# A change to a kernel

A Trainium2 kernel in raw Bass. Each change is traced through the code before it is run; then its result is given, and at the end why.

## The inputs

From the reference program:

~~~python
D_MODEL = 1024
BATCH = 1
SEQ = 1024
DEPTH = 1
RET_HEADS = 4
RET_DK = 128
RET_DV = 256
RET_CHUNK = 128
NSA_HEADS = 8
NSA_KV_GROUPS = 2
NSA_GROUP_HEADS = NSA_HEADS // NSA_KV_GROUPS
NSA_DK = 64
CMP_BLOCK = 32
CMP_STRIDE = 16
CMP_HIDDEN = 256
SEL_BLOCK = 64
SEL_TOPK = 8
WINDOW = 512
D_FF = 2816
CONV_W = 3
EPS = 1e-6
NEG = -1e30
FORCE = 1e9
IN_SIZES = (RET_HEADS * RET_DK, RET_HEADS * RET_DK, RET_HEADS * RET_DV, RET_HEADS * RET_DV,
            NSA_HEADS * NSA_DK,
            NSA_KV_GROUPS * NSA_DK, NSA_KV_GROUPS * NSA_DK, NSA_KV_GROUPS * NSA_DK,
            NSA_KV_GROUPS * NSA_DK, NSA_KV_GROUPS * NSA_DK, NSA_KV_GROUPS * NSA_DK,
            3 * NSA_HEADS, D_MODEL, D_MODEL)
N_IN = sum(IN_SIZES)
_first_inputs = first_inputs
_narrow_inputs = first_inputs
D_MIX = D_MODEL
D_RWKV = D_MIX // 2
D_S5 = D_MIX - D_RWKV
RWKV_HEAD = 64
N_RWKV_HEADS = D_RWKV // RWKV_HEAD
LORA_W = 64
LORA_A = 64
LORA_G = 128
S5_CH = 16
S5_STATE = 64
def setup_inputs(seed=0):
    out = dict(first_inputs(seed))
    for name, value in second_inputs(seed + 1).items():
        if name != "x":
            out[name + "_2"] = value
    return out
def setup_inputs(seed=0):
    import zlib
    import numpy as np
    out = dict(_drawn_inputs(seed))
    spreads = {}
    factors = {'cmp_b1_v': 3.581,
     'b_ada_2': 8.0,
     'rw_w2_2': 8.0,
     'rw_a0_2': 8.0,
     'rw_a2_2': 4.957,
     'rw_k_k_2': 23.07,
     'rw_k_a_2': 7.902,
     'rw_lnx_w_2': 32.166,
     'rw_lnx_b_2': 200.0,
     's5_a_re_2': 64.0,
     's5_a_im_2': 64.0,
     's5_log_dt_2': 64.0,
     's5_b_re_2': 64.0,
     's5_b_im_2': 64.0,
     's5_c_re_2': 64.0,
     's5_c_im_2': 64.0,
     's5_b_glu_2': 28.746,
     's5_gain_2': 24.631}
    for name, (base, spread) in spreads.items():
        noise = np.random.default_rng([zlib.crc32(name.encode()), seed]).standard_normal(out[name].shape)
        drawn = base * np.exp(spread * noise) if base else spread * noise
        out[name] = __import__('jax').numpy.asarray(drawn.astype(out[name].dtype))
    for name, factor in factors.items():
        out[name] = (out[name] * factor).astype(out[name].dtype)
    return out
~~~

## The kernel

This version passes the check below. Parts that the changes do not touch are left out, as marked.

~~~python
from contextlib import ExitStack, contextmanager
import numpy as np
import concourse.bass as bass
from concourse import mybir
P = 128
F32 = mybir.dt.float32
F32R = mybir.dt.float32r
ACT = mybir.ActivationFunctionType
ALU = mybir.AluOpType
AX = mybir.AxisListType.X
S = 1024
D = 1024
KD = D // P
NT = S // P
HALF = 512
NH = S // HALF
FT = 2816 // P
EPS = 1e-6
RQ, RK, RV, RG, NQ = 0, 4, 8, 16, 24
KCR, VCR, KS, VS, KW, VW, GA, GB, GATE = 28, 29, 30, 31, 32, 33, 34, 42, 50
N_PROJ = 51
GATE_COL = 4352
N_GATE = 24
RET_H, RET_DK, RET_DV = 4, 128, 256
NSA_H, NSA_G, NSA_D = 8, 2, 64
NC_PAD, N_CMP = 64, 63
CMP_LEN, CMP_STRIDE, CMP_HID = 32, 16, 256
N_BLK, SEL_K = 16, 8
# ... lines 29 to 36 left out
STEP = 8
# ... lines 38 to 44 left out
    def at(self, name, kib, shape, dtype=F32):
        return self.nc.alloc_sbuf_tensor_at(name, shape, dtype, offset=ARENA + int(kib * KB))
@contextmanager
def phase(nc, names, banks=()):
    with ExitStack() as ctx:
        sems = {n: nc.alloc_semaphore(name=f"{n}_{nc.next_id()}") for n in names.split()}
# ... lines 51 to 53 left out
        nc.clear_and_free_semaphores(list(sems.values()))
        nc.all_engine_barrier()
class Steps:
    def __init__(self, eng, sem, base=0):
        self.eng, self.sem, self.base, self.n = eng, sem, base, 0
    def do(self, ins):
        self.n += 1
        ins.then_inc(self.sem, 1)
        return ins
    def wait(self):
        self.eng.wait_ge(self.sem, self.base + self.n)
    def link(self, ins):
        self.do(ins)
        self.wait()
def both(names):
    return " ".join(f"{n}{b}" for n in names.split() for b in range(2)) + " "
def repeat(eng, n, body, between=None):
    body(0)
    if between:
        between(eng)
    if n == 2:
        body(1)
    elif n > 2:
        with eng.Fori(1, n) as p:
            body(p)
def pairs(eng, n, body, between=None):
    def both_parities(p):
        for b in range(2):
            body(p, b)
# ... lines 83 to 89 stand in the diff
    names += "acc_read0 acc_read1 vector_step scalar_step stored0 stored1 loaded0 loaded1 epilogue_a0 epilogue_a1 epilogue_b0 epilogue_b1 " + extra
    names += RMS_SEMS if norm else ""
    banks = [(n, [P, NH, HALF], F32) for n in ("acc0", "acc1", "tot")[0:3 if norm else 2]]
    hi, lo = rhs
    last_unit = n_units + (1 if then is not None else 0)
    ready_units = 0 if first is None else 1
    def nth(u):
        return u // 2 + 1 - (ready_units if u % 2 == 0 else 0)
    assert then is None or n_units % 2 == 0
    with phase(nc, names, banks) as (block, s, ps):
        acc = [ps["acc0"], ps["acc1"]]
        if norm:
            norm.programs(block, s, ps["tot"], NORM_AT)
        @block.sync
        def _(sp):
            for u in range(ready_units, last_unit):
# ... lines 106 to 108 left out
                tiles, view = (KD, then) if u == n_units else (k_tiles, weight(u))
                sp.dma_start(raw[b][:, 0:tiles, :], view).then_inc(s[f"weight_loaded{b}"], 16)
        @block.gpsimd
        def _(pool):
            for u in range(ready_units, last_unit):
                b = u % 2
                tiles = KD if u == n_units else k_tiles
                pool.wait_ge(s[f"weight_loaded{b}"], 16 * nth(u))
                if u >= 2:
                    pool.wait_ge(s[f"products_done{b}"], u // 2)
                pool_high(nc, w_hi[b][:, 0:tiles, :], raw[b][:, 0:tiles, :], mem.one).then_inc(s[f"hi_done{b}"], 1)
                pool.wait_ge(s[f"hi_done{b}"], nth(u))
                nc.gpsimd.tensor_tensor(w_lo[b][:, 0:tiles, :], raw[b][:, 0:tiles, :], w_hi[b][:, 0:tiles, :],
# ... lines 122 to 127 stand in the diff
                b = u % 2
                if u >= ready_units:
                    pe.wait_ge(s[f"split_done{b}"], nth(u))
                if u >= 2:
                    pe.wait_ge(s[f"acc_read{b}"], u // 2)
                ready = (lambda k: norm.ready(pe, k)) if norm and u == 0 else None
                three_pass(nc, acc[b], w_hi[b], w_lo[b], hi, lo, k_tiles, ready=ready).then_inc(s[f"products_done{b}"], 1)
        epilogue(block, s, acc, ps)
def pool_high(nc, out, x, one):
    return nc.gpsimd.tensor_tensor(out, x, one.unsqueeze(2).broadcast_to(x.shape), ALU.mult)
def three_pass(nc, acc, w_hi, w_lo, hi, lo, k_tiles, w_cols=slice(0, P), ready=None):
    last = None
    for k in range(k_tiles):
        if ready:
            ready(k)
        last = tile_products(nc, acc, w_hi, w_lo, hi, lo, k, k_tiles, w_cols)
    return last
def tile_products(nc, acc, w_hi, w_lo, hi, lo, k, k_tiles, w_cols=slice(0, P), halves=NH):
    for i, (w, x) in enumerate(((w_hi, hi), (w_hi, lo), (w_lo, hi))):
        for t in range(halves):
            last = nc.tensor.matmul(acc[:, t, :], w[:, k, w_cols], x[:, k, t * HALF:(t + 1) * HALF],
                                    start=(k == 0 and i == 0), stop=(k == k_tiles - 1 and i == 2))
# ... lines 150 to 154 left out
PRM = {}
# ... lines 156 to 161 left out
ADA = 256
# ... lines 163 to 170 left out
class FirstTiles:
    def __init__(self, nc, mem, env, ins, gain):
        self.nc, self.env, self.ins = nc, env, ins
# ... lines 174 to 179 left out
        self.rows = [mem.at(f"prm_rows{r}", 193 + 0.5 * r, [P, P]) for r in range(PRM_ROWS)]
# ... lines 181 to 184 left out
    def load_identity(self, sp, s):
        sp.dma_start(self.env["ident"][:], self.ins["k_ident"]).then_inc(s["const_loaded"], 16)
# ... lines 187 to 191 left out
    def act_part(self, act, s, halves):
        nc, env, stats = self.nc, self.env, self.stats
        def square(i):
            act.wait_ge(s[f"x_in{i}"], 16)
            if i >= 2:
                act.wait_ge(s["inverted"], i - 1)
            nc.scalar.activation(self.square[i % 2][:], self.xin[i][:], ACT.Square, accum_out=stats[:, 0, i:i + 1]).then_inc(s["squared"], 1)
        def root(i):
            act.wait_ge(s["inverted"], i + 1)
# ... lines 201 to 205 left out
        def high(i):
# ... lines 207 to 218 left out
    def dve_part(self, dve, s, normed, rows_ps):
        nc, env, stats = self.nc, self.env, self.stats
        steps = Steps(dve, s["start_step"])
        def inverse(i):
            dve.wait_ge(s["squared"], i + 1)
            steps.link(nc.vector.tensor_scalar(stats[:, 1, i:i + 1], stats[:, 0, i:i + 1], 1.0 / D, EPS, ALU.mult, ALU.add))
            nc.vector.reciprocal(stats[:, 1, i:i + 1], stats[:, 1, i:i + 1]).then_inc(s["inverted"], 1)
        def diagonal(i):
# ... lines 227 to 231 left out
            nc.vector.tensor_scalar(self.diag[i % 2][:], env["ident"][:], stats[:, 2, i:i + 1], None, ALU.mult).then_inc(s["diag_done"], 1)
# ... lines 233 to 243 left out
        def low(i):
            c = slice(i * P, (i + 1) * P)
            dve.wait_ge(s["hi_done"], i + 1)
            nc.vector.tensor_tensor(env["lo"][:, :, c], self.mid[i % 2][:], env["hi"][:, :, c], ALU.subtract).then_inc(s["lo_done"], 1)
# ... lines 248 to 263 left out
    def turn_raw(self, pe, s, halves, i):
        nc, ident = self.nc, self.env["ident"]
# ... lines 266 to 284 left out
    def turn_rows(self, pe, s, rows_ps):
        nc, ident = self.nc, self.env["ident"]
# ... lines 287 to 292 left out
def rms_programs(nc, mem, env, block, s, tot, name, at, tails, act_middle=None, ready_sums=None):
    xT, ones, ident = env["xT"], env["ones"], env["ident"]
# ... lines 295 to 326 left out
        steps = Steps(dve, s["norm_step"])
# ... lines 328 to 347 left out
class SplitNorm:
    pool_unit = 1
    def __init__(self, nc, mem, env, name, gain=None, scale=None, shift=None, sums=None):
        self.nc, self.mem, self.env, self.name, self.gain, self.scale, self.shift = nc, mem, env, name, gain, scale, shift
        self.sums = sums
    def programs(self, block, s, tot, at, act_middle=None):
        nc, prm, xT, gain, scale, shift = self.nc, self.env["prm"], self.env["xT"], self.gain, self.scale, self.shift
        hi = self.env["hi"]
# ... lines 356 to 379 left out
    def first_low(self, dve):
        nc, hi, lo = self.nc, self.env["hi"], self.env["lo"]
# ... lines 382 to 384 left out
    def pool_part(self, pool):
        nc, hi, lo = self.nc, self.env["hi"], self.env["lo"]
# ... lines 387 to 394 left out
class TwoNorms(SplitNorm):
    def programs(self, block, s, tot, other, at):
        nc, prm, xT, hi = self.nc, self.env["prm"], self.env["xT"], self.env["hi"]
        ones, ident = self.env["ones"], self.env["ident"]
# ... lines 399 to 403 left out
        first, second = compact[:, 0:NT], compact[:, NT:2 * NT]
# ... lines 405 to 460 left out
def norm_out(nc, mem, env, name, gain, out, sums):
    xT, prm, ident, ones = env["xT"], env["prm"], env["ident"], env["ones"]
    diag = [mem.at(f"{name}_diag{k}", 104 + 0.5 * k, [P, P]) for k in range(KD)]
    compact = mem.at(f"{name}_compact", 110, [P, NT])
    rows = [mem.at(f"{name}_rows{i}", 128 + 4 * i, [P, D]) for i in range(NT)]
    o = out.rearrange("a (i p) d -> (a i) p d", p=P)
    TURNS = 3
    banks = [("tot", [P, HALF], F32)] + [(f"turn{b}", [P, KD, P], F32) for b in range(TURNS)]
# ... lines 469 to 513 left out
def residual_gemm(nc, mem, env, name, weight, rhs, k_tiles, first, sums, xsave, gate=None, norm=None):
    xT, prm = env["xT"], env["prm"]
    sq = mem.at(f"{name}_sq", 202.5, [P, S])
    def epilogue(block, s, acc, ps):
# ... lines 518 to 550 left out
    gemm(nc, mem, name, KD, k_tiles, weight, rhs, epilogue, extra="square_done sum_done x_kept " + (norm.SEMS if norm else ""), first=first,
         norm=norm)
# ... lines 553 to 560 left out
    first = list(range(FT))
# ... lines 562 to 583 left out
def feed_forward(nc, mem, env, name, up, down, kind, norm, sums, spill, xsave, gate=None, w_ada=None):
    xT, prm, ident, ones = env["xT"], env["prm"], env["ident"], env["ones"]
# ... lines 586 to 1060 left out
            steps = Steps(dve, s["vector_step"])
# ... lines 1062 to 1271 left out
def projections_and_retention(nc, mem, env, w_in, projT, Y, s5d, N_, selT, ocmp, then, ins):
    prm, ident, hi, lo = env["prm"], env["ident"], env["hi"], env["lo"]
    N = len(PROJ_UNITS)
# ... lines 1275 to 1279 left out
    at = 104
# ... lines 1281 to 1288 left out
    on = [mem.at(f"ret_on{q}", 183 + q, [P, RET_DV]) for q in range(2)]
# ... lines 1290 to 1299 left out
    rows = mem.at("s5_rows", 172, [GP, 3, P])
# ... lines 1301 to 1330 left out
    bias = mem.at("cmp_bias", 190, [P, NSA_H, NC_PAD])
# ... lines 1332 to 1334 left out
    before = mem.at("cmp_before", 196, [P, N_BLK, N_BLK])
# ... lines 1336 to 1339 left out
    small = mem.at("cmp_small", 206.3125, [P, 4, NSA_H])
# ... lines 1341 to 1353 left out
    banks = [("acc0", [P, NH, HALF], F32), ("acc1", [P, NH, HALF], F32), ("tot", [P, NH, HALF], F32), ("turn", [P, HALF], F32), ("s5", [P, HALF], F32)]
    with phase(nc, names, banks) as (block, s, ps):
# ... lines 1356 to 1373 left out
        sc = side[:].rearrange("p (h c) -> p h c", c=NC_PAD)
# ... lines 1375 to 1506 left out
            def split(u):
                b = u % 2
                pool.wait_ge(s[f"weight_loaded{b}"], 16 * (u // 2 + 1))
                if u >= 2:
                    pool.wait_ge(s[f"products_done{b}"], u // 2)
                pool_high(nc, w_hi[b][:], raw[b][:], mem.one).then_inc(s[f"weight_high{b}"], 1)
                pool.wait_ge(s[f"weight_high{b}"], u // 2 + 1)
                nc.gpsimd.tensor_tensor(w_lo[b][:], raw[b][:], w_hi[b][:], ALU.subtract).then_inc(s[f"weight_split{b}"], 1)
# ... lines 1515 to 1870 left out
        def _(dve):
            steps = Steps(dve, s["vector_step"])
# ... lines 1873 to 1992 left out
            def s5_input_factors():
                wide = lambda v: v.unsqueeze(2).broadcast_to([P, GP, S5_C])
                t0, t1 = (x[:, :, 0:S5_C] for x in ct)
# ... lines 1996 to 2002 left out
            def s5_inputs(q):
# ... lines 2004 to 2011 left out
                t0, t1 = (x[:, :, 0:STEP, :] for x in tmp)
# ... lines 2013 to 2062 left out
            def s5_turns(known):
# ... lines 2064 to 2066 left out
                t0, t1 = (x[:, :, 0:n] for x in ct)
# ... lines 2068 to 2096 left out
            def copy_gates():
                nc.vector.memset(pg[:], 0.0).then_inc(s["pg_cleared"], 1)
                dve.wait_ge(s["gates_turned"], 1)
                nc.vector.tensor_copy(N_["gates"][:], gate_ps).then_inc(s["gates_copied"], 1)
            wide = [P, NSA_H, NC_PAD]
            def tile_softmax(i):
                dve.wait_ge(s["scores_done"], i + 1)
                dve.wait_ge(s["bias_in"], 16 * (i + 1))
                tt(e[:], sc, bias[:], ALU.add).then_inc(s["scores_taken"], 1)
                dve.wait_ge(s["scores_taken"], i + 1)
                steps.link(nc.vector.tensor_reduce(small[:, 0, :], e[:], AX, ALU.max))
                tt(e[:], e[:], small[:, 0, :].unsqueeze(2).broadcast_to(wide), ALU.subtract).then_inc(s["exp_in"], 1)
                dve.wait_ge(s["exp_done"], i + 1)
# ... lines 2110 to 2140 left out
            def tile_output(i):
                dve.wait_ge(s["o_done"], i + 1)
                if i > 0:
                    dve.wait_ge(s["o_stored"], 16 * i)
                gates = N_["gates"][:, i, 0:NSA_H].unsqueeze(2).broadcast_to([P, NSA_H, NSA_D])
                tt(o_tile[:].rearrange("p (h d) -> p h d", d=NSA_D), side[:].rearrange("p (h d) -> p h d", d=NSA_D),
                   gates, ALU.mult).then_inc(s["o_taken"], 1)
            def copy_values(n):
# ... lines 2149 to 2152 left out
                dst = (N_["vs"], N_["vw"])[j]
                nc.vector.tensor_copy(dst[:, 4 * half:4 * half + 4, :].rearrange("p i c -> p (i c)"), side[:]).then_inc(s["vrow_copied"], 1)
# ... lines 2155 to 2217 left out
class SplitTiles:
    pool_unit = 1
    def __init__(self, nc, x, hi, lo):
        self.nc, self.x, self.hi, self.lo = nc, x, hi, lo
    def programs(self, block, s, tot, at):
        nc, x, hi, lo = self.nc, self.x, self.hi, self.lo
# ... lines 2224 to 2229 left out
        def _(dve):
            for k in range(KD):
                dve.wait_ge(s["hi_done"], k + 1)
                nc.vector.tensor_tensor(lo[:, k, :], x(k), hi[:, k, :], ALU.subtract).then_inc(s["lo_done"], 1)
# ... lines 2234 to 2237 left out
def load_queries(nc, sp, qh, projT, selT, ins, h, sem):
    sp.dma_start(qh[0:NSA_D], projT[h * NSA_D + NQ * P:(h + 1) * NSA_D + NQ * P, :]).then_inc(sem, 16)
    sp.dma_start(qh[NSA_D:NSA_D + N_BLK], selT[h // 4 * N_BLK:(h // 4 + 1) * N_BLK, :]).then_inc(sem, 16)
    sp.dma_start(qh[NSA_D + N_BLK:NSA_D + N_KROWS], ins["k_alibi"][h]).then_inc(sem, 16)
def split_queries(nc, steps, one, qh, q_high, q_low):
    low, blk = slice(0, NSA_D), slice(NSA_D, NSA_D + N_KROWS)
    for half in (low, slice(NSA_D, P)):
        steps.link(nc.gpsimd.tensor_tensor(q_high[half], qh[low], one[low].broadcast_to([NSA_D, S]), ALU.mult))
# ... lines 2246 to 2252 stand in the diff
        self.N, self.projT, self.selT, self.ins = N, projT, selT, ins
        self.one = mem.one
        self.raw = [mem.at(f"nsa_kraw{j}", 168 + 8 * j, [P, NSA_G, S]) for j in range(2)]
    def programs(self, block, s, tot, at):
        super().programs(block, s, tot, at)
        nc, N, raw, projT, ins = self.nc, self.N, self.raw, self.projT, self.ins
        rows = NSA_D + N_KROWS
        low = slice(0, NSA_D)
        @block.gpsimd
        def _(pool):
            for j, t in enumerate((KS, KW)):
# ... lines 2264 to 2270 stand in the diff
        @block.scalar
        def _(act):
            act.wait_ge(s["lo_done"], KD)
            for j, (both_parts, blk) in enumerate(((N["ks_both"], N["ks_blk"]), (N["kw_both"], N["kw_blk"]))):
                act.wait_ge(s["keys_in"], 64)
                nc.scalar.activation(both_parts[low], raw[j][low], ACT.Copy).then_inc(s["keys_high"], 1)
                nc.scalar.activation(blk[0:rows], raw[j][0:rows], ACT.Copy).then_inc(s["keys_rest"], 1)
        @block.vector
        def _(dve):
            for j, both_parts in enumerate((N["ks_both"], N["kw_both"])):
                dve.wait_ge(s["keys_high"], j + 1)
                nc.vector.tensor_tensor(both_parts[NSA_D:P], raw[j][low], both_parts[low], ALU.subtract).then_inc(s["keys_rest"], 1)
    def pool_part(self, pool):
        N, s = self.N, self.s
# ... lines 2285 to 2291 stand in the diff
        ks_blk=mem.at("nsa_ks_blk", 144, [P, NSA_G, S], F32R),
        kw_both=mem.at("nsa_kw_both", 152, [P, NSA_G, S], F32R),
        kw_blk=mem.at("nsa_kw_blk", 160, [P, NSA_G, S], F32R),
        vs=mem.at("nsa_vs", 36, [P, NT, P]),
        vw=mem.at("nsa_vw", 187, [P, NT, P]),
        gates=mem.at("nsa_gates", 205.5625, [P, NT, N_GATE]),
# ... lines 2298 to 2322 stand in the diff
    NG = len(GROUPS)
    before.append(NG)
    with phase(nc, names, banks) as (block, s, ps):
        def groups_of(j, parity=None):
            return [n for n in range(before[j], before[j + 1]) if parity is None or n % 2 == parity]
# ... lines 2328 to 2469 stand in the diff
            for j in range(NJ):
                if j + 1 < NJ:
# ... lines 2472 to 2482 stand in the diff
        mbuf = mem.at(f"{name}_other", 200, [P, S])
    st = [mem.at(f"{name}_stage{b}", (128 if store is not None else 92) + 4 * b, [P, S]) for b in range(2)]
    halves = lambda x: x.rearrange("p (h t) -> p h t", h=NH)
    def epilogue(block, s, acc, ps):
        @block.scalar
        def _(act):
            def body(p, b):
                u = 2 * p + b
                act.wait_ge(s[f"acc_read{b}"], p)
                act.dma_start(gbuf[b][:], gate[bass.ds(u * P, P), :]).then_inc(s[f"loaded{b}"], 16)
                act.wait_ge(s[f"loaded{b}"], 16 * p + 16)
                nc.scalar.activation(gbuf[b][:], gbuf[b][:], ACT.Sigmoid).then_inc(s[f"epilogue_a{b}"], 1)
                if store is not None:
                    act.wait_ge(s[f"acc_read{b}"], p + 1)
                    act.dma_start(store[bass.ds(u * P, P), :], st[b][:]).then_inc(s[f"stored{b}"], 16)
                else:
                    act.wait_ge(s["merged"], u)
                    act.dma_start(mbuf[:], other[bass.ds(u * P, P), :]).then_inc(s[f"stored{b}"], 16)
            pairs(act, KD, body)
            for b in range(2):
                act.wait_ge(s[f"stored{b}"], 16 * (KD // 2))
        @block.vector
        def _(dve):
            def body(p, b):
                u = 2 * p + b
                dve.wait_ge(s[f"products_done{b}"], p + 1)
                if store is not None:
                    dve.wait_ge(s[f"stored{b}"], 16 * p)
                dve.wait_ge(s[f"epilogue_a{b}"], p + 1)
                nc.vector.tensor_tensor(halves(st[b][:]), acc[b][:], halves(gbuf[b][:]), ALU.mult).then_inc(s[f"acc_read{b}"], 1)
                if store is None:
                    m_hi, m_lo = split
                    tile = lambda x: x[:, bass.ds(u, 1), :].rearrange("p k t -> p (k t)")
                    dve.wait_ge(s[f"acc_read{b}"], p + 1)
                    dve.wait_ge(s[f"stored{b}"], 16 * p + 16)
                    nc.vector.tensor_tensor(st[b][:], st[b][:], mbuf[:], ALU.add).then_inc(s["merged"], 1)
                    dve.wait_ge(s["merged"], u + 1)
                    nc.vector.tensor_scalar(tile(m_hi), st[b][:], 1.0, None, ALU.mult).then_inc(s[f"epilogue_b{b}"], 1)
                    dve.wait_ge(s[f"epilogue_b{b}"], p + 1)
                    nc.vector.tensor_tensor(tile(m_lo), st[b][:], tile(m_hi), ALU.subtract).then_inc(s["vector_step"], 1)
                    dve.wait_ge(s["vector_step"], u + 1)
            pairs(dve, KD, body)
    return epilogue
# ... lines 2526 to 2550 left out
    at, count = {}, {b: 0 for b in RWKV_BANKS}
# ... lines 2552 to 2624 left out
def rwkv(nc, mem, env, zT, rw, ins, then, channel):
    prm, ident, hi, lo, xT = env["prm"], env["ident"], env["hi"], env["lo"], env["xT"]
    T, NL = RWKV_TILES, RWKV_LEVELS
    at = rwkv_bank_uses()
    GT, H, ST, eyew = (mem.at(f"rw_{n}", 4 * i, [P, 16, L]) for i, n in enumerate(("GT", "H", "ST", "eyew")))
    rh = mem.at("rw_rh", 16, [P, S])
    Y = [mem.at(f"rw_y{b}", 20 + 4 * b, [P, S]) for b in range(2)]
# ... lines 2632 to 2653 left out
    rows = [slice(0, L), slice(L, P)]
# ... lines 2655 to 2660 left out
    banks = [(n, [P, 2, HALF], F32) for n in "XWPQ"]
    with phase(nc, names, banks) as (block, s, ps):
        X, W, PB, QB = (ps[n] for n in "XWPQ")
        def free(eng, b, *key):
            if at[(b, *key)] > 0:
                eng.wait_ge(s[f"read_{b}"], at[(b, *key)])
# ... lines 2667 to 2691 left out
        def _(pe):
# ... lines 2693 to 2890 left out
            def gates(f):
# ... lines 2892 to 3064 left out
                nc.scalar.activation(tile_of(hi, f), Y[f % 2][:], ACT.Copy).then_inc(s["high"], 1)
# ... lines 3066 to 3132 left out
            steps = Steps(pool, s["pool_step"])
# ... lines 3134 to 3186 left out
            nc.gpsimd.tensor_tensor(w_lo[:], raw[:], w_hi[:], ALU.subtract).then_inc(s["weight_split"], 1)
# ... lines 3188 to 3190 left out
            st = Steps(dve, s["vector_step"])
# ... lines 3192 to 3396 left out
def projections2_and_s5(nc, mem, env, w_in2, proj2T, uperm, yperm, xsave, gated, gate_rs, s5d, sums, rw, ins):
    prm, hi, lo, xT = env["prm"], env["hi"], env["lo"], env["xT"]
    units = list(range(UU, N_PROJ2)) + [ZLO, ZG] + list(range(ZLO))
    opened = {ZLO: rw["lora"], ZG: rw["glo"]}
    N, NU, NG = N_PROJ2 + 4, N_PROJ2 - UU, 4
# ... lines 3402 to 3433 left out
    norm = TwoNorms(nc, mem, env, "norm_mix2", gain=PRM["norm_final"], scale=ADA + 8, shift=ADA, sums=sums)
# ... lines 3435 to 3442 left out
    banks = [("acc0", [P, NH, HALF], F32), ("acc1", [P, NH, HALF], F32), ("tot", [P, NH, HALF], F32), ("zy", [P, NH, HALF], F32)]
    with phase(nc, names, banks) as (block, s, ps):
# ... lines 3445 to 3487 left out
        def _(pool):
            def split(u):
                b = u % 2
                pool.wait_ge(s[f"weight_loaded{b}"], 16 * (u // 2 + 1))
                if u >= 2:
                    pool.wait_ge(s[f"products_done{b}"], u // 2)
                n = tiles_of(u)
                pool_high(nc, w_hi[b][:, 0:n, :], raw[b][:, 0:n, :], mem.one).then_inc(s[f"weight_high{b}"], 1)
                pool.wait_ge(s[f"weight_high{b}"], u // 2 + 1)
                nc.gpsimd.tensor_tensor(w_lo[b][:, 0:n, :], raw[b][:, 0:n, :], w_hi[b][:, 0:n, :], ALU.subtract).then_inc(s[f"weight_split{b}"], 1)
# ... lines 3498 to 3545 left out
                nc.tensor.transpose(tot[0:NT, 1, 0:P], compact[:], env["ident"][:]).then_inc(s["gate_turned"], 1)
# ... lines 3547 to 3549 left out
                    last = nc.tensor.matmul(tot[:, h, c:c + P], env["ident"][0:NT, i:i + 1].broadcast_to([NT, P]), row[:], start=True, stop=True)
# ... lines 3551 to 3580 left out
        def _(act):
            rows = yperm.rearrange("(g o c) j m -> o j c g m", o=2, c=S5_C)
            def store(u):
# ... lines 3584 to 3587 left out
                if u < NU:
                    nc.scalar.activation(permuted(b, 0), in_chunks(b, 0), ACT.Copy).then_inc(s[f"acc_half{b}"], 1)
                    dst = uperm.rearrange("r j m -> r (j m)")[u * P:(u + 1) * P, :]
                else:
                    if u == NU:
                        act.wait_ge(s["rest_done"], 1)
                    dst = opened.get(t, stage[b])[:]
                    nc.scalar.activation(dst.rearrange("p (h t) -> p h t", h=NH), acc[b][:], ACT.Identity,
                                         scale=rest[:, t:t + 1]).then_inc(s[f"acc_half{b}"], 1)
                    dst = proj2T[t * P:(t + 1) * P, :]
# ... lines 3598 to 3613 left out
            def gate(u):
# ... lines 3615 to 3662 left out
        def _(dve):
            steps = Steps(dve, s["vector_step"])
# ... lines 3665 to 3746 left out
            nc.vector.reciprocal(compact[:], compact[:]).then_inc(s["gate_inverse"], 1)
            read(N - 1)
class GatedTiles:
    SEMS = "x_back0 x_back1 gated_scaled "
    pool_unit = 1
    def __init__(self, nc, mem, env, gated, gate_rs, xsave):
        self.nc, self.env, self.gated, self.gate_rs, self.xsave = nc, env, gated, gate_rs, xsave
# ... lines 3754 to 3758 left out
    def programs(self, block, s, tot, at):
        nc, prm, hi, lo, zz, rs, xT = self.nc, self.env["prm"], self.env["hi"], self.env["lo"], self.zz, self.rs, self.env["xT"]
# ... lines 3761 to 3769 left out
        def _(dve):
            for k in range(4):
# ... lines 3772 to 3775 left out
                nc.vector.tensor_tensor(lo[:, 4 + k, :], zz[:, k, :], hi[:, 4 + k, :], ALU.subtract).then_inc(s["lo_done"], 1)
# ... lines 3777 to 3839 left out
def build(nc, ins, out):
    mem = Memory(nc)
    env = dict(
        xT=mem.at("xT", 0, [P, KD, S]),
        prm=mem.at("prm", 32, [P, PRM_COLS]),
        ident=mem.at("ident", 34, [P, P]),
        ones=mem.at("ones", 35, [P, P]),
        hi=mem.at("h_hi", 40, [P, KD, S], F32R),
        lo=mem.at("h_lo", 72, [P, KD, S], F32R),
    )
    mem.one = env["ones"][:, 0:1]
    mem.weights = [[mem.at(f"{n}{b}", at + 4 * b, [P, KD, P], F32 if n == "raw" else F32R) for b in range(2)]
                   for n, at in (("raw", 104), ("whi", 112), ("wlo", 120))]
    h = (env["hi"], env["lo"])
    scratch = lambda name, shape: nc.dram_tensor(name, shape, F32, kind="Internal").ap()
    projT = scratch("projT", [N_PROJ * P, S])
    proj2T = scratch("proj2T", [N_PROJ2 * P, S])
    yaT = scratch("yaT", [D, S])
    ocmp = scratch("ocmp", [P, NT, NSA_H * NSA_D])
    selT = scratch("selT", [NSA_G * N_BLK, S])
# ... lines 3860 to 3866 left out
    s5d = dict(vin=scratch("s5_vin", [P, GP, 2, P]), wc=scratch("s5_wc", [P, 2, GP, STEP + 1, S5_C]),
               tab=scratch("s5_tab", [P, 3, GP, NCK]), kall=scratch("s5_kall", [S5_C, S5_G, STEP, S5_C]))
    w_in = ins["w_in"].rearrange("a (k p) n -> (a p) k n", p=P)
# ... lines 3870 to 3879 stand in the diff
         gated_epilogue(nc, mem, "nsa_out", projT[GB * P:(GB + KD) * P, :], other=yaT, split=merged), extra="merged ", first=0, then=columns(ins["w_out"], KD)(0))
    sums, sums_g = (mem.at(f"square_sums{i}", (36, 202.5)[i], [P, S]) for i in range(2))
    residual_gemm(nc, mem, env, "mix_out", columns(ins["w_out"], KD), merged, KD, 0, sums, xmid)
    up = ins["w_up"].rearrange("a (k p) n -> (a p) k n", p=P)
    rows = lambda w: (lambda f: w.rearrange("a (f p) n -> f (a p) n", p=P)[f])
# ... lines 3885 to 3892 left out
    residual_gemm(nc, mem, env, "mix2_out", columns(ins["w_out_2"], KD), h, KD, 0, sums, xmid, gate=ADA + 16, norm=channel)
    up2 = [ins[n].rearrange("a (k p) n -> (a p) k n", p=P) for n in ("ffn_w_gate_2", "ffn_w_up_2")]
    feed_forward(nc, mem, env, "ffn2", lambda i, f: up2[i][:, :, f * P:f * P + P], rows(ins["ffn_w_down_2"]), "silu",
                 (None, ADA + 32, ADA + 24), [(None, sums)], spill, xmid, gate=ADA + 40)
# ... lines 3897 to 3909 left out
~~~

## The check

Each version is built for the chip and then run in the instruction-level simulator with its race detector on. The run must end, and the outputs must be finite and agree with the reference within bounds. A version can fail by a data race, a semaphore race, a deadlock, NaN or inf, wrong values, a read of memory that it has not written, or a refusal by the build. The simulator fills memory that was never written with NaN and refuses most reads of bytes that still belong to an earlier tile.

## Change 1, to the kernel above

~~~diff
--- before.py
+++ after.py
@@ -83,7 +83,7 @@
     repeat(eng, n // 2, both_parities, between)
     if n % 2:
         body(n // 2, 0)
-def gemm(nc, mem, name, n_units, k_tiles, weight, rhs, epilogue, extra="", norm=None, first=None, then=None):
+def gemm(nc, mem, name, n_units, k_tiles, weight, rhs, epilogue, extra="", norm=None, first=None, then=None, after=None):
     order = (1, 0) if first == 1 else (0, 1)
     raw, w_hi, w_lo = ([x[b] for b in order] for x in mem.weights)
     names = "weight_loaded0 weight_loaded1 hi_done0 hi_done1 split_done0 split_done1 products_done0 products_done1 "
@@ -122,6 +122,8 @@
                                         ALU.subtract).then_inc(s[f"split_done{b}"], 1)
                 if norm and u == norm.pool_unit:
                     norm.pool_part(pool)
+            if after:
+                after(pool)
         @block.tensor
         def _(pe):
             for u in range(n_units):
@@ -2246,7 +2248,7 @@
     steps.link(nc.gpsimd.tensor_tensor(q_low[blk], qh[blk], one[blk].broadcast_to([N_KROWS, S]), ALU.mult))
     return nc.gpsimd.tensor_tensor(q_low[low], qh[low], q_high[low], ALU.subtract)
 class SplitTilesAndKeys(SplitTiles):
-    SEMS = "keys_in keys_high keys_rest edges_in query_in query_step query_split "
+    SEMS = "keys_in keys_high keys_rest edges_in query_in query_step query_split second_in second_step second_split "
     pool_unit = 5
     def __init__(self, nc, mem, x, hi, lo, N, projT, selT, ins):
         super().__init__(nc, x, hi, lo)
@@ -2264,7 +2266,7 @@
                 k = projT[t * P:(t + 1) * P, :].rearrange("(g d) t -> d g t", d=NSA_D)
                 pool.dma_start(raw[j][low], k).then_inc(s["keys_in"], 16)
                 pool.dma_start(raw[j][NSA_D:rows], ins[("k_krows", "k_wrows")[j]]).then_inc(s["keys_in"], 16)
-            load_queries(nc, pool, N["qh"][0], projT, self.selT, ins, 0, s["query_in"])
+            load_queries(nc, pool, N["qh"], projT, self.selT, ins, 0, s["query_in"])
             pool.dma_start(N["edges"][:], ins["k_edges"]).then_inc(s["edges_in"], 16)
             pool.dma_start(N["eye"][:], ins["k_ident"]).then_inc(s["edges_in"], 16)
             pool.wait_ge(s["edges_in"], 32)
@@ -2285,7 +2287,15 @@
         pool.wait_ge(s["query_in"], 48)
         pool.wait_ge(s["keys_rest"], 4)
         steps = Steps(pool, s["query_step"])
-        split_queries(self.nc, steps, self.one, N["qh"][0], N["q_high"][0], N["q_low"][0]).then_inc(s["query_split"], 1)
+        split_queries(self.nc, steps, self.one, N["qh"], N["q_high"][0][0], N["q_low"][0][0]).then_inc(s["query_split"], 1)
+        load_queries(self.nc, pool, N["q_raw"][0][1], self.projT, self.selT, self.ins, 1, s["second_in"])
+    def second_queries(self, pool):
+        N, s = self.N, self.s
+        pool.wait_ge(s["query_split"], 1)
+        pool.wait_ge(s["second_in"], 48)
+        steps = Steps(pool, s["second_step"])
+        split_queries(self.nc, steps, self.one, N["q_raw"][0][1], N["q_high"][0][1], N["q_low"][0][1]).then_inc(s["second_split"], 1)
+        pool.wait_ge(s["second_split"], 1)
 def nsa_buffers(mem):
     return dict(
         ks_both=mem.at("nsa_ks_both", 136, [P, NSA_G, S], F32R),
@@ -2298,25 +2308,28 @@
         edges=mem.at("nsa_edges", 184, [P, 2 * P], F32R),
         eye=mem.at("nsa_eye", 185, [P, P], F32R),
         o=mem.at("nsa_o", 56, [P, NT, NSA_H * NSA_D]),
-        qh=[mem.at(f"att_q{b}", (200, 128)[b], [P, S]) for b in range(2)],
-        q_high=[mem.at(f"att_q_high{b}", 168 + 4 * b, [P, S], F32R) for b in range(2)],
-        q_low=[mem.at(f"att_q_low{b}", 176 + 4 * b, [P, S], F32R) for b in range(2)],
+        qh=mem.at("att_q", 200, [P, S]),
+        q_high=[[mem.at(f"att_q_high{e}{b}", at + 4 * b, [P, S], F32R) for b in range(2)] for e, at in enumerate((168, 88))],
+        q_low=[[mem.at(f"att_q_low{e}{b}", at + 4 * b, [P, S], F32R) for b in range(2)] for e, at in enumerate((176, 96))],
+        q_raw=[[mem.at(f"att_q_raw{e}{b}", at + 4 * b, [P, S]) for b in range(2)] for e, at in enumerate((176, 96))],
     )
 def nsa_attend(nc, mem, env, N, projT, selT, ocmp, then, ins):
     ident, hi, lo = env["ident"], env["hi"], env["lo"]
-    qh, q_high, q_low = N["qh"], N["q_high"], N["q_low"]
-    prob = [mem.at(f"att_prob{r}", 108 + 8 * r, [P, S]) for r in range(2)]
-    probT = [mem.at(f"att_probT{r}", 124 + 8 * r, [P, NT, P]) for r in range(2)]
-    small = [mem.at(f"att_small{r}", 204 + 0.5 * r, [P, 4]) for r in range(2)]
+    q_raw, q_high, q_low = N["q_raw"], N["q_high"], N["q_low"]
+    prob = [mem.at(f"att_prob{b}", 108 + 8 * b, [P, S]) for b in range(2)]
+    probT = [mem.at(f"att_probT{i}", at, [P, NT, P]) for i, at in enumerate((124, 132, 192, 196))]
+    small = [mem.at(f"att_small{b}", 204 + 0.5 * b, [P, 4]) for b in range(2)]
     raw, w_hi, w_lo = (x[0][:, 0:4, :] for x in mem.weights)
-    names = both("q_in q_split scores_done max_done exp_done inverted scaled grouped group_copied o_done o_read") + "o_in0 o_in1 o_in2 o_in3 o_in4 o_in5 o_in6 o_in7 vector_step pool_step weight_loaded weight_high weight_split"
-    banks = [(f"sc{r}", [P, S], F32) for r in range(2)] + [(f"{n}{r}", [P, HALF], F32) for n in ("pt", "ob") for r in range(2)]
-    JOBS = [(h, i, r) for h in range(NSA_H) for i in range(NT) for r in range(2)]
-    NJ, PER_HEAD = len(JOBS), 2 * NT
+    NP = NSA_H // 2
+    names = both("scores_done max_done exp_done inverted scaled grouped group_copied o_done o_read q_in q_split")
+    names += "o_in0 o_in1 o_in2 o_in3 o_in4 o_in5 o_in6 o_in7 vector_step pool_step weight_loaded weight_high weight_split"
+    banks = [(f"sc{b}", [P, S], F32) for b in range(2)] + [(f"{n}{b}", [P, HALF], F32) for n in ("pt", "ob") for b in range(2)]
+    JOBS = [(p, b, i, r) for p in range(NP) for i in range(NT) for r in range(2) for b in range(2)]
+    NJ, PER_PAIR = len(JOBS), 4 * NT
     first = lambda i, r: 0 if r == 0 else max(0, i - WINDOW // P)
     tiles = lambda i, r: i + 1 - first(i, r)
     GROUPS, before = [], []
-    for j, (h, i, r) in enumerate(JOBS):
+    for j, (p, b, i, r) in enumerate(JOBS):
         before.append(len(GROUPS))
         for g in range(-(-tiles(i, r) // 4)):
             GROUPS.append((j, 4 * g, min(4, tiles(i, r) - 4 * g)))
@@ -2328,142 +2341,142 @@
         @block.sync
         def _(sp):
             sp.dma_start(raw, then).then_inc(s["weight_loaded"], 16)
-            for h in range(1, NSA_H):
-                p, b = divmod(h, 2)
-                before_it = p - 1 + b
-                if before_it > 0:
-                    sp.wait_ge(s[f"q_split{b}"], before_it)
-                load_queries(nc, sp, qh[b], projT, selT, ins, h, s[f"q_in{b}"])
-                if h == 1:
+            for p in range(1, NP):
+                for b in range(2):
+                    if p > 1:
+                        sp.wait_ge(s[f"scores_done{b}"], PER_PAIR // 2 * (p - 1))
+                    load_queries(nc, sp, q_raw[p % 2][b], projT, selT, ins, 2 * p + b, s[f"q_in{b}"])
+                if p == 1:
                     for i in range(NT):
                         sp.dma_start(N["o"][:, i, :], ocmp[:, i, :]).then_inc(s[f"o_in{i}"], 16)
         @block.gpsimd
         def _(pool):
             steps = Steps(pool, s["pool_step"])
-            def split(h):
-                p, b = divmod(h, 2)
-                pool.wait_ge(s[f"q_in{b}"], 48 * (p + b))
-                if p > 0:
-                    pool.wait_ge(s["scores_done1"], NT * (h - 1))
-                split_queries(nc, steps, mem.one, qh[b], q_high[b], q_low[b]).then_inc(s[f"q_split{b}"], 1)
-            split(1)
+            def split(p, b):
+                pool.wait_ge(s[f"q_in{b}"], 48 * p)
+                if p > 1:
+                    pool.wait_ge(s[f"scores_done{b}"], PER_PAIR // 2 * (p - 1))
+                split_queries(nc, steps, mem.one, q_raw[p % 2][b], q_high[p % 2][b], q_low[p % 2][b]).then_inc(s[f"q_split{b}"], 1)
             pool.wait_ge(s["weight_loaded"], 16)
             pool_high(nc, w_hi, raw, mem.one).then_inc(s["weight_high"], 1)
             pool.wait_ge(s["weight_high"], 1)
             nc.gpsimd.tensor_tensor(w_lo, raw, w_hi, ALU.subtract).then_inc(s["weight_split"], 1)
-            for h in range(2, NSA_H):
-                split(h)
+            for p in range(1, NP):
+                for b in range(2):
+                    split(p, b)
         @block.tensor
         def _(pe):
             def scores(j):
-                h, i, r = JOBS[j]
-                p, b = divmod(h, 2)
-                if i == 0 and h > 0:
-                    pe.wait_ge(s[f"q_split{b}"], p + b)
-                pe.wait_ge(s[f"exp_done{r}"], j // 2)
+                p, b, i, r = JOBS[j]
+                if i == 0 and r == 0 and p > 0:
+                    pe.wait_ge(s[f"q_split{b}"], p)
+                pe.wait_ge(s[f"exp_done{b}"], j // 2)
                 n, f, rows = tiles(i, r) * P, first(i, r) * P, NSA_D + N_KROWS
                 both_parts, high = (N["ks_both"], N["ks_blk"]) if r == 0 else (N["kw_both"], N["kw_blk"])
                 q = slice(i * P, (i + 1) * P)
                 for c in range(0, n, HALF):
                     w = min(HALF, n - c)
-                    out, k = ps[f"sc{r}"][:, c:c + w], slice(f + c, f + c + w)
+                    out, k = ps[f"sc{b}"][:, c:c + w], slice(f + c, f + c + w)
                     edge, diagonal = n > WINDOW and r == 1 and c == 0, c + w == n
-                    nc.tensor.matmul(out, q_low[b][0:rows, q], high[0:rows, p // 2, k], start=True, stop=False, skip_group_check=True)
-                    last = nc.tensor.matmul(out, q_high[b][:, q], both_parts[:, p // 2, k], start=False, stop=not (edge or diagonal), skip_group_check=True)
+                    nc.tensor.matmul(out, q_low[p % 2][b][0:rows, q], high[0:rows, p // 2, k], start=True, stop=False, skip_group_check=True)
+                    last = nc.tensor.matmul(out, q_high[p % 2][b][:, q], both_parts[:, p // 2, k], start=False, stop=not (edge or diagonal), skip_group_check=True)
                     if edge:
                         last = nc.tensor.matmul(out[:, 0:P], N["eye"][:], N["edges"][:, P:2 * P], start=False, stop=True, skip_group_check=True)
                     if diagonal:
                         last = nc.tensor.matmul(out[:, w - P:w], N["eye"][:], N["edges"][:, 0:P], start=False, stop=True, skip_group_check=True)
-                last.then_inc(s[f"scores_done{r}"], 1)
+                last.then_inc(s[f"scores_done{b}"], 1)
             def turns(j):
-                r = JOBS[j][2]
-                pe.wait_ge(s[f"scaled{r}"], j // 2 + 1)
+                b = j % 2
+                pe.wait_ge(s[f"scaled{b}"], j // 2 + 1)
                 for n in groups_of(j):
                     _, t0, nt = GROUPS[n]
                     pe.wait_ge(s[f"group_copied{n % 2}"], n // 2)
                     for t in range(nt):
-                        last = nc.tensor.transpose(ps[f"pt{n % 2}"][:, t * P:(t + 1) * P], prob[r][:, (t0 + t) * P:(t0 + t + 1) * P], ident[:])
+                        last = nc.tensor.transpose(ps[f"pt{n % 2}"][:, t * P:(t + 1) * P], prob[b][:, (t0 + t) * P:(t0 + t + 1) * P], ident[:])
                     last.then_inc(s[f"grouped{n % 2}"], 1)
-            def values(j):
-                h, i, r = JOBS[j]
-                p, b = divmod(h, 2)
-                for n in groups_of(j):
+            def values(m):
+                p, _, i, r = JOBS[2 * m]
+                for n in groups_of(2 * m) + groups_of(2 * m + 1):
                     pe.wait_ge(s[f"group_copied{n % 2}"], n // 2 + 1)
-                out = ps[f"ob{i % 2}"][b * NSA_D:(b + 1) * NSA_D, 0:P]
+                out = [ps[f"ob{i % 2}"][b * NSA_D:(b + 1) * NSA_D, 0:P] for b in range(2)]
                 if r == 0:
-                    if h == 0:
+                    if p == 0:
                         pe.wait_ge(s[f"o_in{i}"], 16)
-                    pe.wait_ge(s[f"o_read{i % 2}"], h * (NT // 2) + i // 2)
-                    nc.tensor.matmul(out, N["o"][:, i, h * NSA_D:(h + 1) * NSA_D], ident[:], start=True, stop=False)
+                    pe.wait_ge(s[f"o_read{i % 2}"], p * (NT // 2) + i // 2)
+                    for b in range(2):
+                        h = 2 * p + b
+                        nc.tensor.matmul(out[b], N["o"][:, i, h * NSA_D:(h + 1) * NSA_D], ident[:], start=True, stop=False)
                 v = N["vs"] if r == 0 else N["vw"]
                 cols = slice(p // 2 * NSA_D, (p // 2 + 1) * NSA_D)
                 for t in range(tiles(i, r)):
-                    last = nc.tensor.matmul(out, v[:, first(i, r) + t, cols], probT[r][:, t, :],
-                                            start=False, stop=(r == 1 and t == tiles(i, r) - 1))
-                last.then_inc(s[f"o_done{r}"], 1)
+                    end = t == tiles(i, r) - 1
+                    for b in range(2):
+                        last = nc.tensor.matmul(out[b], v[:, first(i, r) + t, cols], probT[(2 * m + b) % 4][:, t, :],
+                                                start=False, stop=(r == 1 and end))
+                        if end:
+                            last.then_inc(s[f"o_done{b}"], 1)
             scores(0)
             scores(1)
             for j in range(NJ):
                 if j + 2 < NJ:
                     scores(j + 2)
                 turns(j)
-                if j > 0:
-                    values(j - 1)
-            values(NJ - 1)
+                if j > 1 and j % 2 == 0:
+                    values(j // 2 - 1)
+            values(NJ // 2 - 1)
         def copy_group(eng, n, op):
             j, t0, nt = GROUPS[n]
-            r = JOBS[j][2]
             eng.wait_ge(s[f"grouped{n % 2}"], n // 2 + 1)
-            if j >= 2:
-                eng.wait_ge(s[f"o_done{r}"], j // 2)
-            dst = probT[r][:, t0:t0 + nt, :].rearrange("p t c -> p (t c)")
+            if j >= 4:
+                eng.wait_ge(s[f"o_done{j % 2}"], j // 2 - 1)
+            dst = probT[j % 4][:, t0:t0 + nt, :].rearrange("p t c -> p (t c)")
             op(dst, ps[f"pt{n % 2}"][:, 0:nt * P]).then_inc(s[f"group_copied{n % 2}"], 1)
         @block.scalar
         def _(act):
             def exps(j):
-                h, i, r = JOBS[j]
-                act.wait_ge(s[f"max_done{r}"], j // 2 + 1)
+                p, b, i, r = JOBS[j]
+                act.wait_ge(s[f"max_done{b}"], j // 2 + 1)
                 if j >= 2:
                     n = before[j - 1] - 1
                     act.wait_ge(s[f"grouped{n % 2}"], n // 2 + 1)
                 n = tiles(i, r) * P
-                nc.scalar.activation(prob[r][:, 0:n], ps[f"sc{r}"][:, 0:n], ACT.Exp, bias=small[r][:, 0:1],
-                                     accum_out=small[r][:, 1:2]).then_inc(s[f"exp_done{r}"], 1)
+                nc.scalar.activation(prob[b][:, 0:n], ps[f"sc{b}"][:, 0:n], ACT.Exp, bias=small[b][:, 0:1],
+                                     accum_out=small[b][:, 1:2]).then_inc(s[f"exp_done{b}"], 1)
             exps(0)
             exps(1)
             for j in range(NJ):
-                for n in groups_of(j, 0):
+                for n in groups_of(j):
                     copy_group(act, n, lambda o, x: nc.scalar.activation(o, x, ACT.Copy))
                 if j + 2 < NJ:
                     exps(j + 2)
         @block.vector
         def _(dve):
             def maxima(j):
-                h, i, r = JOBS[j]
-                dve.wait_ge(s[f"scores_done{r}"], j // 2 + 1)
-                dve.wait_ge(s[f"exp_done{r}"], j // 2)
-                nc.vector.tensor_reduce(small[r][:, 0:1], ps[f"sc{r}"][:, 0:tiles(i, r) * P], AX, ALU.max, negate=True).then_inc(s[f"max_done{r}"], 1)
+                p, b, i, r = JOBS[j]
+                dve.wait_ge(s[f"scores_done{b}"], j // 2 + 1)
+                dve.wait_ge(s[f"exp_done{b}"], j // 2)
+                nc.vector.tensor_reduce(small[b][:, 0:1], ps[f"sc{b}"][:, 0:tiles(i, r) * P], AX, ALU.max, negate=True).then_inc(s[f"max_done{b}"], 1)
             steps = Steps(dve, s["vector_step"])
             def weight(j):
-                h, i, r = JOBS[j]
-                dve.wait_ge(s[f"exp_done{r}"], j // 2 + 1)
-                dve.wait_ge(s[f"scaled{r}"], j // 2)
-                nc.vector.reciprocal(small[r][:, 2:3], small[r][:, 1:2]).then_inc(s[f"inverted{r}"], 1)
-                gate = (1 + r) * NSA_H + h
+                p, b, i, r = JOBS[j]
+                dve.wait_ge(s[f"exp_done{b}"], j // 2 + 1)
+                dve.wait_ge(s[f"scaled{b}"], j // 2)
+                nc.vector.reciprocal(small[b][:, 2:3], small[b][:, 1:2]).then_inc(s[f"inverted{b}"], 1)
+                gate = (1 + r) * NSA_H + 2 * p + b
                 n = tiles(i, r) * P
-                dve.wait_ge(s[f"inverted{r}"], j // 2 + 1)
-                nc.vector.tensor_scalar(prob[r][:, 0:n], prob[r][:, 0:n], small[r][:, 2:3], N["gates"][:, i, gate:gate + 1],
-                                        ALU.mult, ALU.mult).then_inc(s[f"scaled{r}"], 1)
-            def output(j):
-                h, i, r = JOBS[j]
-                p, b = divmod(h, 2)
+                dve.wait_ge(s[f"inverted{b}"], j // 2 + 1)
+                nc.vector.tensor_scalar(prob[b][:, 0:n], prob[b][:, 0:n], small[b][:, 2:3], N["gates"][:, i, gate:gate + 1],
+                                        ALU.mult, ALU.mult).then_inc(s[f"scaled{b}"], 1)
+            def output(m):
+                p, _, i, r = JOBS[2 * m]
                 if r == 0:
                     return
-                dve.wait_ge(s["o_done1"], j // 2 + 1)
-                rows, c = slice(b * NSA_D, (b + 1) * NSA_D), slice(i * P, (i + 1) * P)
-                out = ps[f"ob{i % 2}"][rows, 0:P]
-                steps.link(nc.vector.tensor_copy(hi[rows, p, c], out))
-                nc.vector.tensor_tensor(lo[rows, p, c], out, hi[rows, p, c], ALU.subtract).then_inc(s[f"o_read{i % 2}"], 1)
+                for b in range(2):
+                    dve.wait_ge(s[f"o_done{b}"], m + 1)
+                c = slice(i * P, (i + 1) * P)
+                out = ps[f"ob{i % 2}"][:, 0:P]
+                steps.link(nc.vector.tensor_copy(hi[:, p, c], out))
+                nc.vector.tensor_tensor(lo[:, p, c], out, hi[:, p, c], ALU.subtract).then_inc(s[f"o_read{i % 2}"], 1)
             maxima(0)
             maxima(1)
             weight(0)
@@ -2472,11 +2485,9 @@
                     weight(j + 1)
                 if j + 2 < NJ:
                     maxima(j + 2)
-                for n in groups_of(j, 1):
-                    copy_group(dve, n, lambda o, x: nc.vector.tensor_copy(o, x))
-                if j > 0:
-                    output(j - 1)
-            output(NJ - 1)
+                if j > 2 and j % 2 == 1:
+                    output((j - 3) // 2)
+            output(NJ // 2 - 1)
 def gated_epilogue(nc, mem, name, gate, store=None, other=None, split=None):
     gbuf = [mem.at(f"{name}_gate{b}", 192 + 4 * b, [P, S]) for b in range(2)]
     if store is None:
@@ -3870,10 +3881,10 @@
     Y = [mem.at(f"ret_Y{h}", 136 + 8 * h, [P, 2, S]) for h in range(RET_H)]
     N = nsa_buffers(mem)
     projections_and_retention(nc, mem, env, w_in, projT, Y, s5d, N, selT, ocmp, columns(ins["w_ret_o"], KD)(0), ins)
+    keys = SplitTilesAndKeys(nc, mem, lambda k: Y[k // 2][:, k % 2, :], env["hi"], env["lo"], N, projT, selT, ins)
     gemm(nc, mem, "ret_out", KD, KD, columns(ins["w_ret_o"], KD), h,
-         gated_epilogue(nc, mem, "ret_out", projT[GA * P:(GA + KD) * P, :], store=yaT),
-         norm=SplitTilesAndKeys(nc, mem, lambda k: Y[k // 2][:, k % 2, :], env["hi"], env["lo"], N, projT, selT, ins), first=1,
-         extra=SplitTilesAndKeys.SEMS)
+         gated_epilogue(nc, mem, "ret_out", projT[GA * P:(GA + KD) * P, :], store=yaT), norm=keys, first=1,
+         extra=SplitTilesAndKeys.SEMS, after=keys.second_queries)
     nsa_attend(nc, mem, env, N, projT, selT, ocmp, columns(ins["w_nsa_o"], 4)(0), ins)
     merged = (mem.at("merged_hi", 128, [P, KD, S], F32R), mem.at("merged_lo", 160, [P, KD, S], F32R))
     gemm(nc, mem, "nsa_out", KD, 4, columns(ins["w_nsa_o"], 4), h,
~~~

### Trace

1. Hunks in order.
- `gemm` gains `after`, called at the end of its gpsimd program.
- `SEMS` gains `second_in second_step second_split`.
- `load_queries` and `split_queries` for head 0 now use the single `N["qh"]` (200 KiB). Head 1 is loaded in `pool_part` and split in `second_queries`.
- `nsa_buffers`: `q_high` at 168/172 and 88/92, `q_low` at 176/180 and 96/100, `q_raw` at the same addresses as `q_low`.
- `nsa_attend`: four `probT` (124, 132, 192, 196). Jobs are ordered (p, i, r, b) with b innermost. `q_in`, `q_split`, `scores_done` and `o_done` are re-counted, all group copies go to the scalar engine, and outputs are 128 partitions wide.
- `build`: `keys` is made first, with `after=keys.second_queries`.

2. Does the new layout overlap live bytes? `lo` covers 72..104 at 4 KiB per tile, so 88..104 is tiles 4 to 7. Attention writes `lo[:, p, c]` for p at most 3, which ends at 88, and `nsa_o` covers 56..72, above `hi` tiles 0 to 3. `prob` takes 108..112 and 116..120. `probT` takes 124..128, 132..136 and 192..200. `nsa_ks_both` starts at 136, the split weights use 104..108, 112..116 and 120..124, `vw` ends at 191 and `small` starts at 204. Nothing overlaps.

3. Is the head 1 load in ret_out safe? `q_raw[0][1]` is 180..184, inside `nsa_kraw1` (176..184). `pool.wait_ge(s["keys_rest"], 4)` precedes it. Those four increments are two scalar `blk` copies and two vector subtracts, each subtract behind `keys_high`, so every read of the raw keys is over. `q_high[0][1]` at 172..176 is freed by the same wait. The ret_out stages (128..136) and gates (192..200) are elsewhere. `pool_unit = 5` runs before `after`, since units run to 7. The load gives 48 on `second_in`, and `second_queries` waits for 48 and then for `second_split`.

4. Is the split in place correct? Both `q_high` halves read `qh[low]` first, linked. Then `q_low[blk]` rewrites partitions from 64 with their own values, linked. Last, `q_low[low] = qh[low] - q_high[low]` is elementwise on the same bytes. No source is overwritten before its last other use, and the operands are SBUF, legal on GpSimd.

5. Do the job counts agree? NJ = 4*8*2*2 = 128, `PER_PAIR` = 32, and each `scores_done{b}` gains 16 per pair. Job j has b = j % 2 and m = j // 2. `copy_group` at j = 4 waits `o_done0 >= 1`, which is values(0), the reader of slot 0. At j = 127 it waits `o_done1 >= 62`, which is values(61), the reader of slot 3. These agree.

6. Can the pipeline lock? PE at j = 2 does scores(4), turns(2), values(0). scores(4) needs exps(2), which needs maxima(2) (vector j = 0) and turns(0). values(0) needs the copies of jobs 0 and 1, which the scalar engine makes before exps(3). Vector reaches output(0) at j = 3, after weight(4). weight(4) needs exps(4), reached on the scalar queue after copies(2), and those need turns(2) only. In the middle, copies(64) needs values(30), issued at PE j = 62. At the end PE runs values(62) at j = 126 and then values(63), while vector runs output(62) at j = 127 and then output(63). The `o_read` wait p*4 + i//2 matches one increment per (p, i). No cycle.

7. Do two open accumulation groups in one `ob` bank clear each other? The outputs are partitions 0..63 and 64..127, so quadrants 0-1 and 2-3. The Trainium skill's "PSUM" page says a `first_mm` clears the bank only on the quadrants written, so these groups are independent. `output` waits on both `o_done` counters before reading all partitions, and the next write waits `o_read`. No collision. The `pt` banks have one reader, fenced by `group_copied`.

8. Are the query buffers reused safely? The p = 2 load into `q_raw[0][b]` overwrites `q_low[0][b]`, last read by pair 0, and waits `scores_done{b} >= 16`. For p = 3, buffer 1 waits for 32, so pair 1 is complete. Pool's writes of `q_high` carry the same waits. The p = 1 buffers are free after the phase barrier. The data hazards close.

9. Are the increments of `q_in{b}` still ordered with the waits? Old sync code held each later load on `q_split{b}`, and the matching split had already waited for `q_in{b}`. That wait is removed. New sync code issues p = 1 with no wait (+48 on `q_in0`), then p = 2 after `scores_done0 >= 16` (+48 on the same semaphore). Pool's split(1, 0) waits `q_in0 >= 48`.

10. Does `scores_done0 >= 16` imply that split(1, 0) passed its wait? The sixteenth increment is job 30. PE waits for `q_split0 >= 1` only in scores(32), since the condition is `p > 0`. Jobs 0 to 31 depend on exps, maxima, turns, copies and values. values waits for `o_in{i}`, separate DMAs on semaphores other than `q_in0`. Pool's other products are `weight_high` and `weight_split`, on which none of those jobs waits. No path leads from the wait for 48 to the p = 2 load.

11. Could queue order supply the missing edge? All these loads go through sync. The Trainium skill's "DMA: Bandwidth & Descriptors" page says completion is not FIFO per issuing engine, and that two DMAs in flight on one semaphore let a wait pass on the later one's early increments. Queue order alone thus does not keep a p = 2 increment from filling part of the 48 meant for p = 1. `q_in1` has the same gap.

12. Does it recur at p = 3? That load waits `scores_done0 >= 32`, reached at job 62, which proves split(1, 0) but not split(2, 0), whose wait is `q_in0 >= 96`. PE needs `q_split0 >= 2` only at job 64. The p = 3 increments are therefore unordered with the wait for 96 too.

13. Layout, in-place split, probT ring, PSUM groups and pipeline order close. The fault met first is the shared `q_in0`/`q_in1`: its consumer edge went when the load stopped waiting for `q_split`, and `scores_done` fences only the buffer. With typical timing the p = 1 loads finish long before job 30, so values would probably be right, but a detector that asks for an ordering should report the semaphore. The remaining doubt is whether the detector treats one queue's DMA increments as ordered. The forecast is a semaphore race on `q_in`.

Verdict before the run: it fails with a semaphore race (chance of passing: 23 in 100).

### Result

The version failed with a semaphore race.

~~~text
SemaphoreRace: SP (I-8084) increments semaphore 118:q_in0_8042 from 48 to 64 and is not ordered after Pool (I-8106)'s wait for it >= 48, which can be met by SP (I-8071) (incremented it to 48) and also by this update: on hardware the wait may pass after either.
~~~

## Trying a fix

Steps 9 to 12 found it: SP (I-8084) raises `q_in0` from 48 to 64 unordered with Pool (I-8106)'s wait for 48. Each load with `p > 1` must also await `q_split{b}` at `p - 1`, covering both parities and step 12's recurrence; `scores_done{b}` still guards the buffer.

~~~diff
--- before.py
+++ after.py
@@ -2346,4 +2346,5 @@
                     if p > 1:
                         sp.wait_ge(s[f"scores_done{b}"], PER_PAIR // 2 * (p - 1))
+                        sp.wait_ge(s[f"q_split{b}"], p - 1)
                     load_queries(nc, sp, q_raw[p % 2][b], projT, selT, ins, 2 * p + b, s[f"q_in{b}"])
                 if p == 1:
~~~

`q_split{b}` reaches `p - 1` only when `split(p - 1, b)` has ended, after its wait for `48 * (p - 1)`. The next `q_in{b}` increments therefore follow that wait for p = 2 and 3, both parities. No cycle arises: that split needs only earlier loads and earlier scores. No space changes. The remaining risk is a fault elsewhere in the reordered pipeline that this race hid; the recounted waits there agree, so a pass is likely. Chance of passing: 85 in 100.

The patched version passed the check.

The patched version passed in the simulator; it was not run on a chip. The added wait cures the race for p = 2 and p = 3 on both parities. It gives up only the freedom to start such a load before the previous pair's split of that parity has ended. Pool also splits the weights before these query splits, behind `weight_loaded`, which is an earlier load on sync too, so there is still no cycle.

## Why change 1 failed

The message reports an increment that the wait did not count. Such an increment is safe when it is ordered after that wait, or after the increments that the wait counted; here it was ordered after neither. Before the change, `before_it` held every later load on a `q_in{b}` behind `q_split{b}`.

The Trainium skill's DMA page gives the hardware side, as in step 11. A chip has the hazard at p = 3: `split(2, 0)` could read an incomplete `q_raw[0][0]` if a p = 2 load were still in flight after job 62; not run.

The trace in hindsight. The forecast was right. Steps 9 and 10 decided it, and step 12's p = 3 case recounts correctly too (job 62 against job 64). The message names only the p = 2 pair.

The result settles step 13's doubt: the detector does not take one queue's DMA increments as ordered with Pool's wait. The patched version keeps the layout, the in-place split, the `probT` ring and the pipeline order, and passes in the simulator. Step 8's reuse waits also stay, but its "The data hazards close" held only once the wait on `q_in{b}` was sound.

To carry over. When a load's wait is changed from the consumer's done-semaphore to one that only shows the buffer is free, check that the new wait also proves that the consumer passed its earlier wait on the load's shared DMA semaphore, or that all the increments which that wait counted had arrived.
